# A change to a kernel

A Trainium2 kernel in raw Bass. Each change is traced through the code before it is run; then its result is given, and at the end why.

## The inputs

From the reference program:

~~~python
D_MODEL = 1024
BATCH = 1
SEQ = 1024
DEPTH = 2
DEC_BATCH = 8
DEC_SEQ = 4
PAST_LEN = 256
PAGE_SIZE = 128
N_A_LAYERS = DEPTH // 2
N_B_LAYERS = DEPTH - N_A_LAYERS
D_RNN = D_MODEL
N_RG_BLOCKS = 8
RG_BLOCK = D_RNN // N_RG_BLOCKS
RG_CONV_W = 4
RG_C = 8.0
HEAD_DIM = 64
N_HEADS = D_MODEL // (2 * HEAD_DIM)
D_K = N_HEADS * 2 * HEAD_DIM
D_V = N_HEADS * 2 * HEAD_DIM
ATTN_SCALE = HEAD_DIM ** -0.5
D_FF = 3 * D_MODEL
FFN_CONV_W = 3
N_BUCKETS = 32
MAX_DISTANCE = 128
Q_BLOCK = 128
EPS = 1e-6
NEG_INF = -1e30
kernel_name = 'yoco_rglru_diffattn_step'
~~~

The reference program's inputs, by name, type and shape:

~~~text
x_prompt: float32 [1, 1024, 1024]
x_sample: float32 [8, 4, 1024]
state_rglru_h: float32 [1, 8, 1024]
state_rglru_conv: float32 [1, 8, 3, 1024]
state_ffn_conv: float32 [2, 8, 2, 6144]
cache_k: float32 [20, 128, 8, 2, 64]
cache_v: float32 [20, 128, 8, 128]
page_table: int32 [8, 2]
rel_bias: float32 [32, 8]
norm_mix: float32 [2, 1024]
norm_ffn: float32 [2, 1024]
final_norm: float32 [1024]
rg_w_in: float32 [1, 1024, 2048]
rg_conv_w: float32 [1, 4, 1024]
rg_conv_b: float32 [1, 1024]
rg_w_a: float32 [1, 8, 128, 128]
rg_b_a: float32 [1, 1024]
rg_w_x: float32 [1, 8, 128, 128]
rg_b_x: float32 [1, 1024]
rg_lambda: float32 [1, 1024]
rg_w_out: float32 [1, 1024, 1024]
kv_norm: float32 [1024]
w_kv: float32 [1024, 2048]
attn_w_q: float32 [1, 1024, 1024]
lam_q1: float32 [1, 64]
lam_k1: float32 [1, 64]
lam_q2: float32 [1, 64]
lam_k2: float32 [1, 64]
attn_subln: float32 [1, 128]
attn_w_o: float32 [1, 1024, 1024]
ffn_w_up: float32 [2, 1024, 6144]
ffn_conv_w: float32 [2, 3, 6144]
ffn_conv_b: float32 [2, 6144]
ffn_w_down: float32 [2, 3072, 1024]
~~~

## The kernel

This version passes the check below. Parts that the changes do not touch are left out, as marked.

~~~python
from contextlib import ExitStack
import numpy as np
import concourse.bass as bass
from concourse import mybir
P = 128
D = 1024
KT = D // P
SEQ = 1024
NB, NS = 8, 4
TS = NB * NS
T = SEQ + TS
NCH = 3
CH = T // NCH
# ... lines 14 to 20 left out
FT = DFF // P
GROUPS = FT // 2
RW = 4
FW = 3
# ... lines 25 to 32 left out
U_A = U_F0 + F_UNITS
# ... lines 34 to 36 left out
A_RG = 0
A_OUT = A_RG + 4 * KT
A_A = A_OUT + KT
A_O = A_A + 2
# ... lines 41 to 50 left out
def accs_after():
# ... lines 52 to 57 left out
    return out + [A_O + o + 1 for o in range(KT)] + [None] * F_UNITS
AFTER = accs_after()
assert len(AFTER) == NU
def in_ffn(u):
    return U_F0 <= u < U_A or u >= U_F1
# ... lines 63 to 76 stand in the diff
    return range(4 * (f % 2), 4 * (f % 2) + 4)
def ffn_order():
    steps, ops, halves = [], [], []
    def down(g, outs):
# ... lines 81 to 92 left out
    return {e: n for n, e in enumerate(steps)}, {e: n for n, e in enumerate(ops)}, halves
RAW_PARTS = ("b11", "b21", "b12", "b22")
# ... lines 95 to 101 stand in the diff
        name = "dve_lo" if on_dve(op) else "op_lo"
        had[name] += 1
        out[op] = name, had[name]
    return out, had
LOW, LOWS = lows()
# ... lines 107 to 125 left out
    return units
UNIT = unit_places()
# ... lines 128 to 140 stand in the diff
        if half[0] == "d" and half[1] >= GROUPS - 2:
            b = 2 + half[2]
# ... lines 143 to 154 left out
def up_banks(f):
    return 3 if f % 2 else 0
# ... lines 157 to 164 left out
C_GMIX0, C_GFFN0, C_GKV, C_GMIX1, C_GFFN1, C_GOUT = (8 * i for i in range(6))
# ... lines 166 to 175 left out
LINE = SEQ + P
# ... lines 177 to 221 left out
def places():
    banks, turn, used, ring = {}, {}, [0] * 8, 0
# ... lines 224 to 230 left out
        banks[e], turn[e] = z, used[z]
# ... lines 232 to 234 left out
BANK, TURN = places()
FINAL = 5 * KT
FLO = (0, 400, 800)
# ... lines 238 to 246 left out
def program(nc, I, O, S):
# ... lines 248 to 250 left out
    with ExitStack() as ctx:
        top = [(nc.sbuf_base + 63) // 64 * 64]
        def at(name, shape, dt, offset):
            assert offset + 4 * int(np.prod(shape[1:])) <= nc.sbuf_usable_end, name
            return nc.alloc_sbuf_tensor_at(name, shape, dt, offset=offset)
# ... lines 256 to 260 left out
        X = sb("x", [P, KT, T])
# ... lines 262 to 264 left out
        XNH = sb("xn_hi", [P, KT, T], F32R)
        XNL = sb("xn_lo", [P, KT, T], F32R)
# ... lines 267 to 276 left out
        EPSC = sb("eps", [P, 1])
# ... lines 278 to 284 left out
        SUBG = sb("subln_scaled", [P, 1])
# ... lines 286 to 293 left out
        RINV = sb("inverse_rms", [P, T])
        l0 = top[0]
        LINEW = 1088
        Z = [sb(f"line{i}", [P, LINEW]) for i in range(7)]
# ... lines 298 to 324 left out
        def region(lo, hi):
# ... lines 326 to 340 left out
            (SLO if low else SHI)[s, j] = tiles_at[n](f"s{s}_{'lo' if low else 'hi'}{j}", [P, CH], F32R)
# ... lines 342 to 350 left out
        QHI, QLO, KHI, KLO = ([] for _ in range(4))
# ... lines 352 to 385 left out
        PS = ctx.enter_context(nc.psum_tensor("psum", [P, 8, 512], F32))
        def sem(name):
            return ctx.enter_context(nc.semaphore(name))
# ... lines 389 to 392 left out
        acc_done = sem("acc_done")
        acc_free = [sem("acc_free0"), sem("acc_free1")]
        sq_done, sum_done, sum_mm, root_done = (
            sem(n) for n in ("sq_done", "sum_done", "sum_mm", "root_done"))
# ... lines 397 to 406 left out
        rec_state, rec_tap, rec_used, xc_ready, xch_ready, xcl_ready, gel_ready, s_ready, exp_ready, sqrt_ready, h_done, y_done = (
            sem(n) for n in ("rec_state", "rec_tap", "rec_used", "xc_ready", "xch_ready", "xcl_ready",
# ... lines 409 to 415 stand in the diff
            def __init__(self, l):
                self.l = l
            def __getitem__(self, name):
                return FSEMS[name]
            def at(self, name, n):
                return FSEMS[name], n + self.l * FULL[name]
        FS = [Layer(0), Layer(1)]
# ... lines 423 to 445 left out
        rg_out = sem("rg_out")
# ... lines 447 to 452 left out
        block = ctx.enter_context(nc.Block())
        def col(c, n=None):
            return COL[:, c:c + 1] if n is None else COL[:, bass.ds(n + c, 1)]
# ... lines 456 to 463 left out
        def tile(region, k, i=None, m=1):
# ... lines 465 to 470 left out
        def val(base, i=None, m=0):
            return base if i is None else i * m + base
        def wait_acc(eng, a, i=None, m=0):
            eng.wait_ge(acc_done, val(a + 1, i, m))
        def wait_read(eng, a, i=None, m=0):
            eng.wait_ge(acc_free[a % 2], val(a // 2 + 1, i, m // 2))
        def wait_room(eng, a, i=None, m=0):
# ... lines 478 to 493 left out
        def wait_half(eng, l, half):
            b, n, _ = HALF[half]
# ... lines 496 to 505 stand in the diff
            return eng.tensor_tensor(out_lo, op_src(op), out_hi.bitcast(F32), ALU.subtract
                                     ).then_inc(FS[l][LOW[op][0]], 1)
        def op_src(op):
            if op[0] == "t2":
                return WSUM[:, :, :]
# ... lines 511 to 519 stand in the diff
            return line[:, FW - 1:FW - 1 + CH]
        def h_hi(f):
            return XNH[:, KT - 1, :] if f == FT - 1 else HHI[:, f % 3, :]
        def h_lo(f):
# ... lines 524 to 533 stand in the diff
            eng.wait_ge(ev_free[BANK[e]], TURN[e] + 1)
        def wait_weights_read(eng, g):
            for b in range(halves(g)):
                wait_event_read(eng, "w", g, b)
        def wait_raw(eng, n):
            if n == 0:
                eng.wait_ge(q0_ready, 1)
            elif n == 1:
                wait_read(eng, A_A + 1)
            else:
                eng.wait_ge(raw_done, 3 * (n - 1))
# ... lines 545 to 554 left out
        def _(sp):
# ... lines 556 to 612 left out
            def strip(h):
                line = S["line"][h:h + 1, P - 1:P - 1 + P * (LINE - 1)]
# ... lines 615 to 686 left out
        def _(pool):
# ... lines 688 to 703 left out
            def straight(lo, hi):
                for u in range(lo, hi):
                    split(u, AFTER[u - 2] if u >= 2 else 0)
# ... lines 707 to 713 left out
            def ffn(l, a_end):
                for op in OP:
                    if l and op[0] == "d" and op[1] == GROUPS - 1:
                        break
                    if OP[op] < EARLY:
                        pool.wait_ge(acc_done, a_end - 1)
                    if not on_dve(op):
                        low(l, op, op_hi(op), op_lo(op))
# ... lines 722 to 746 left out
            def split_scaled(n):
# ... lines 748 to 756 left out
                gain = C_GKV if n % 3 else C_GMIX1
# ... lines 758 to 766 left out
            def low_qk(n):
                h, k = divmod(n, 3)
                hi, lo = ((QHI, QLO), (KHI, KLO))[k]
# ... lines 770 to 790 left out
        def _(pe):
# ... lines 792 to 799 left out
            def unit(u, a, lows=None, release=False):
                pe.wait_ge(w_lo, whole(u))
                wait_room(pe, a)
                if lows is None and not release:
                    s = u % 2
                    for c in range(NCH):
                        cols = slice(c * CH, (c + 1) * CH)
# ... lines 807 to 813 left out
                for k in range(KT):
                    if lows is not None:
                        pe.wait_ge(nlo_done, lows + k + 1)
                    last = product(u % 2, k, a, XNH[:, k, :], XNL[:, k, :], k == 0, k == KT - 1)
                    if release and k < KT - 1:
# ... lines 819 to 825 stand in the diff
                    pe.wait_ge(line_read, 1)
                pe.wait_ge(sum_done, (KT - 1) * (r + 1))
                pe.matmul(PS[:, z, :], ONES[:, :], Z[2][:, 0:512], start=True, stop=True)
                pe.matmul(PS[:, z + 1, :], ONES[:, :], Z[2][:, 512:SEQ], start=True, stop=True)
                pe.matmul(PS[:, y, lo:lo + TS], ONES[:, :], Z[2][:, SEQ:T], start=True, stop=True
                          ).then_inc(sum_mm, 1)
            def bias_line():
                pe.wait_ge(root_done, 2)
# ... lines 834 to 902 left out
            def ffn(l, norm, a_end):
                q = FS[l]
                def block(z, op, k, hi, lo, start):
                    out = PS[:, z, 0:CH]
                    pe.matmul(out, op_hi(op)[:, k, :], hi, start=start, stop=False, skip_group_check=True)
                    pe.matmul(out, op_lo(op)[:, k, :], hi, start=False, stop=False, skip_group_check=True)
                    return pe.matmul(out, op_hi(op)[:, k, :], lo, start=False, stop=True, skip_group_check=True)
                def ready(op):
                    wait_low(pe, l, op)
                def straight(f, val):
                    if f:
                        pe.wait_ge(*q.at("k_read", 2 * f - 1 + val))
                    for k in range(KT):
# ... lines 916 to 923 stand in the diff
                def part(z, op, hi, lo, start):
                    ready(op)
                    for k in range(4):
                        last = block(z, op, k, hi[k], lo[k], start and k == 0)
                    last.then_inc(q["mm"], 1)
                def third(region, k0, c):
                    return [region[:, k0 + k, c * CH:(c + 1) * CH] for k in range(4)]
                def sums(s):
# ... lines 932 to 946 stand in the diff
                        elif f == 2:
                            pe.wait_ge(*q.at("a_read", 2))
                        else:
# ... lines 950 to 956 stand in the diff
                        pe.wait_ge(*q.at("copied", copies(f, "p5")))
                        s_ready(f, 4)
                        part(b, ("b22", f), *sums(4), False)
                    def p4():
# ... lines 961 to 968 stand in the diff
                        pe.wait_ge(*q.at("copied", copies(f, "p1")))
                        s_ready(f, 2)
                        part(a, ("t2", f), *sums(2), False)
                    def p7():
                        pe.wait_ge(*q.at("copied", copies(f, "p6")))
                        s_ready(f, 3)
# ... lines 975 to 997 stand in the diff
                def down(g, outs, pair_before):
                    for o in outs:
                        z, op = down_banks(g, o), ("d", g, o // 2)
                        n = outs_before(pair_before) + o - outs[0] + KT * (g == GROUPS - 1)
# ... lines 1002 to 1014 left out
                        for c in range(NCH):
                            for t in range(2):
                                k, f = 2 * (o % 2) + t, 2 * g + t
                                for w, r, first, end in ((op_hi(op), h_hi(f), t == 0, False),
                                                         (op_lo(op), h_hi(f), False, False),
                                                         (op_hi(op), h_lo(f), False, t == 1)):
                                    last = pe.matmul(PS[:, z + c, 0:CH], w[:, k, :], r[:, c * CH:(c + 1) * CH],
# ... lines 1022 to 1028 stand in the diff
                    down(GROUPS - 2, range(KT), FT - 1)
                    down(GROUPS - 1, range(KT), FT - 1)
            ffn(0, 1, A_OUT + KT)
            pe.wait_ge(*FS[0].at("x_read", KT * GROUPS - 1))
            unit(U_A, A_A, lows=2 * KT)
            pe.wait_ge(w_lo, whole(U_A + 1))
            pe.wait_ge(*FS[0].at("x_read", KT * GROUPS))
            wait_room(pe, A_A + 1)
            for k in range(KT):
                last = product((U_A + 1) % 2, k, A_A + 1, XNH[:, k, :], XNL[:, k, :], k == 0,
                               k == KT - 1)
                if k == 6:
                    pe.wait_ge(root_done, 4)
# ... lines 1042 to 1057 left out
            def fill(n):
                for j in range(pos[0], min(pos[0] + n, PRODUCTS)):
# ... lines 1060 to 1069 left out
                    s, cols = (U_A + m) % 2, slice(c * CH, (c + 1) * CH)
# ... lines 1071 to 1260 left out
            def final(n):
                c, o = final_piece(n)
                cols = final_cols(c)
                z = n % 6
                if n < 6:
                    f = FT - 2 + n // 3
                    what, done = (("a_read", 2 * f + 2), ("b_read", f + 1), ("c_read", f + 1))[n % 3]
# ... lines 1268 to 1286 left out
            def final_sums(c, z, line, first, end):
                n = FW_[c] // QUARTERS
                for j in range(QUARTERS):
                    lo = FLO[c] + n * j
# ... lines 1291 to 1324 left out
        def _(act):
            step = Steps(act, act_step)
            def square(r, k):
                if k >= 2:
                    act.wait_ge(sum_done, (KT - 1) * r + max(1, k - 2))
                act.activation(squares(r, k), X[:, k, :], ACT.Square).then_inc(sq_done, 1)
            def high(gain, k):
# ... lines 1332 to 1338 stand in the diff
                act.activation(RINV[:, SEQ:T], PS[:, y, lo:lo + TS], ACT.Sqrt, bias=EPSC[:, :],
                               scale=1.0 / D).then_inc(root_done, 1)
            def norm_after_units(l, r, a0, gain, released):
                q = FS[l]
                def base(j):
                    act.activation(STMP[j][:, 0], X[:, j, CH:2 * CH], ACT.Copy, scale=col(gain + j)
                                   ).then_inc(q["s_base"], 1)
                def s_high(j, s):
# ... lines 1347 to 1355 stand in the diff
                    if l and k == 4:
                        for s in range(2):
# ... lines 1358 to 1360 left out
                    if 4 <= k < KT - 2:
                        for s in (1, 2, 3):
                            s_high(k - 4, s)
# ... lines 1364 to 1385 stand in the diff
                act.activation(op_hi(op) if out is None else out, op_src(op), ACT.Copy).then_inc(FS[l]["op_hi"], 1)
            def top(l, op):
                if l and op[:2] == ("d", GROUPS - 1):
                    act.wait_ge(*FS[l].at("mm", STEP["p4", FT - 1] + 1))
                    wait_src(act, l, op)
                    weights_top(l, op, last_hi(op[2]))
                else:
                    act.wait_ge(*FS[l].at("mm", SLOT[op][1]))
                    wait_src(act, l, op)
                    weights_top(l, op)
# ... lines 1396 to 1408 stand in the diff
                act.wait_ge(sum_done, KT - 1)
                wait_acc(act, acc_rec(n))
                act.activation(as_acc((Z[1], Z[3])[n][:, 0:T]), acc(acc_rec(n)), ACT.Copy
                               ).then_inc(acc_free[acc_rec(n) % 2], 1)
            def bias_line():
                act.wait_ge(line_mm, 1)
                act.activation(BLN[:, 0:SEQ].rearrange("h (c n) -> h c n", c=2), PS[0:NH, 6:8, :],
                               ACT.Copy, scale=-1.0).then_inc(line_read, 1)
# ... lines 1417 to 1539 left out
            def ffn(l):
# ... lines 1541 to 1547 left out
                def tap(f, v):
# ... lines 1549 to 1553 left out
                    act.activation((Z[6], Z[3])[v][:, 0:m], Z[4 + v][:, 0:m], ACT.Identity,
                                   scale=col(w), bias=col(w + FW * 2 * FT)).then_inc(q["tap_done"], 1)
# ... lines 1556 to 1558 left out
                def high_h(f):
# ... lines 1560 to 1562 left out
                    elif f >= 3:
                        act.wait_ge(*q.at("mm", STEP["d", (f - 3) // 2, KT - 1] + 1))
                    act.activation(h_hi(f), Z[2][:, 0:T], ACT.Copy).then_inc(q["hh_ready"], 1)
                def before_next(f):
                    if half_down(f):
# ... lines 1568 to 1571 left out
                        top(l, ("b21", f + 1))
                        tap(f, 1)
                        top(l, ("t1", f + 1))
                        gelu(f)
# ... lines 1576 to 1590 stand in the diff
                    late = not half_down(f - 1)
                    if late:
                        tap(f - 1, 1)
                    if f > 1:
                        act.wait_ge(*q.at("hl_ready", f - 1 if late else f))
# ... lines 1596 to 1632 left out
            act.activation(RT[0:32 * NCH, :], PS[0:32 * NCH, 6, 0:CH], ACT.Sqrt, bias=EPSC[0:32 * NCH, :],
                           scale=1.0 / D).then_inc(root_done, 2)
# ... lines 1635 to 1675 left out
            def weights_back(g):
# ... lines 1677 to 1679 left out
                for half in range(halves(g)):
                    e = ("w", g, half)
                    wait_event(act, *e)
                    lo, hi = 512 * half, min(n, 512 * half + 512)
# ... lines 1684 to 1833 left out
        def _(dve):
            step = Steps(dve, dve_step)
            MUL, ADD, SUB = ALU.mult, ALU.add, ALU.subtract
# ... lines 1837 to 1867 left out
            def add_square(r, k):
                if k:
                    dve.wait_ge(sq_done, KT * r + k + 1)
                    if k > 1:
                        dve.wait_ge(sum_done, (KT - 1) * r + k - 1)
                    dve.tensor_tensor(Z[2][:, 0:T], squares(r, 0) if k == 1 else Z[2][:, 0:T],
                                      squares(r, k), ADD).then_inc(sum_done, 1)
# ... lines 1875 to 2066 left out
            def weight_low(l, op):
                dve.wait_ge(*FS[l].at("op_hi", OP[op] + 1))
                low_part(dve, l, op, op_hi(op), op_lo(op))
            def first_sums(l, f):
                q = FS[l]
                first = raw(("b11", f))
                wait_low(dve, l, ("b11", f))
# ... lines 2074 to 2093 stand in the diff
                def s_sums(j):
                    t = STMP[j]
                    def scaled(k, c):
                        return X[:, k, c * CH:(c + 1) * CH], col(gain + k)
                    dve.wait_ge(*q.at("s_base", j + 1))
                    dve.scalar_tensor_tensor(t[:, 1], *scaled(j + 4, 1), t[:, 0], MUL, ADD).then_inc(q["s_sum"], 1)
                    dve.wait_ge(*q.at("s_sum", 4 * j + 1))
                    dve.scalar_tensor_tensor(t[:, 2], *scaled(j, 0), t[:, 1], MUL, SUB).then_inc(q["s_sum"], 1)
                    dve.scalar_tensor_tensor(t[:, 3], *scaled(j, 0), t[:, 0], MUL, SUB).then_inc(q["s_sum"], 1)
                    dve.wait_ge(*q.at("s_sum", 4 * j + 3))
                    dve.scalar_tensor_tensor(t[:, 0], *scaled(j + 4, 0), t[:, 2], MUL, ADD).then_inc(q["s_sum"], 1)
                def s_low(j, s):
# ... lines 2106 to 2123 stand in the diff
                            dve.wait_ge(kv_out[s], outs_by(3 * NH - 2 + s))
                    if 4 <= k < KT - 2:
# ... lines 2126 to 2152 stand in the diff
                dve.wait_ge(fin_done, n + 1)
                dve.tensor_tensor(x, PS[:, n % 6, 0:FW_[c]], x, ADD).then_inc(fin_read, 1)
            def x_add(l, g, o):
                dve.wait_ge(*FS[l].at("mm", STEP["d", g, o] + 1))
# ... lines 2157 to 2168 stand in the diff
                    dve.tensor_tensor(line[:, h0 + 2 * CH:h0 + SEQ], PS[:, z, 0:left], RINV[:, 2 * CH:SEQ], MUL)
                    dve.tensor_tensor(samples(line, h0)[:, :, h0:h0 + NS],
                                      PS[:, z, left:CH].rearrange("p (b s) -> p b s", b=NB),
                                      RINV[:, SEQ:T].rearrange("p (b s) -> p b s", b=NB), MUL
                                      ).then_inc(q["k_read"], 1)
                def gate_first(f):
# ... lines 2175 to 2181 stand in the diff
                def value_first(f):
                    line = Z[4][:, h0:h0 + CH]
                    dve.wait_ge(*q.at("copied", copies(f, "p6")))
                    dve.wait_ge(*q.at("mm", STEP["p3", f] + 1))
                    dve.tensor_tensor(line, line, PS[:, up_banks(f) + 1, 0:CH], ADD).then_inc(q["b_read"], 1)
                def value_second(f):
                    line = Z[4][:, h0 + CH:h0 + 2 * CH]
                    dve.wait_ge(*q.at("copied", copies(f, "p5")))
                    dve.wait_ge(*q.at("mm", STEP["p7", f] + 1))
                    dve.tensor_tensor(line, line, PS[:, up_banks(f), 0:CH], ADD).then_inc(q["a_read"], 1)
                def value_scaled(f):
                    dve.wait_ge(*q.at("b_read", f + 1))
                    dve.wait_ge(*q.at("a_read", 2 * f + 1))
                    both = Z[4][:, h0:h0 + 2 * CH]
                    step(dve.tensor_tensor(both, both, RINV[:, 0:2 * CH], MUL))
                def gate_second(f):
# ... lines 2198 to 2203 stand in the diff
                def conv_start(f, v):
                    dve.wait_ge(*q.at("tap_done", 2 * f + 1 + v))
                    conv_first(Z[4 + v], (Z[6], Z[3])[v], taps(f, v), None, FW - 1)
                def conv_end(f, v):
                    src, tmp, w = Z[4 + v], (Z[6], Z[3])[v], taps(f, v)
                    n = LINE_END
                    dve.scalar_tensor_tensor(tmp[:, 0:n], src[:, h0:h0 + n], w[h0], tmp[:, 0:n], MUL, ADD
                                             ).then_inc(q["gc_ready" if v else "vc_ready"], 1)
                    c = v * FT + f
                    dve.tensor_copy(FTAIL[:, c, 0, :], src[:, SEQ:SEQ + FW - 1])
                    dve.tensor_copy(FTAIL[:, c, 1:NB + 1, :],
                                    samples(src, FW - 1)[:, :, NS:NS + FW - 1]).then_inc(q["u_used"], 1)
# ... lines 2216 to 2224 left out
                def low_h(f):
                    dve.wait_ge(*q.at("hh_ready", f + 1))
                    dve.wait_ge(*q.at("hf_ready", f + 1))
                    dve.tensor_tensor(h_lo(f), Z[2][:, 0:T], h_hi(f).bitcast(F32), SUB).then_inc(q["hl_ready"], 1)
                def outs(*at):
                    for o in at:
                        if f < FT - 1:
                            x_add(l, (f - 2) // 2, 4 * (f % 2) + o)
                        elif l:
                            final_add(2 * o)
                            final_add(2 * o + 1)
                        else:
# ... lines 2237 to 2267 stand in the diff
                    gate_second(f)
                    if f < FT - 1 and not half_down(f):
                        for v in range(2):
                            conv_start(f, v)
# ... lines 2272 to 2281 stand in the diff
                    if f < FT - 1:
                        first_sums(l, f + 1)
                        weight_low(l, ("b21", f + 1))
                    outs(2)
                    gated(f)
                    outs(3)
                    if f < FT - 1:
                        fourth_sum(l, f + 1)
                        low_h(f)
# ... lines 2291 to 2297 stand in the diff
                    low_plain(2 * KT, k - 1)
            low_plain(2 * KT, KT - 1)
            for k in range(KT):
                add_square(2, k)
            dve.wait_ge(*FS[0].at("tail_out", 16))
# ... lines 2303 to 2308 left out
            dve.wait_ge(root_done, 6)
            dve.reciprocal(RT[0:32 * NCH, :], RT[0:32 * NCH, :]).then_inc(third_ready, 1)
# ... lines 2311 to 2317 left out
            def low_first(n):
                hi, lo = ((QHI, QLO), (KHI, KLO))[n]
# ... lines 2320 to 2335 left out
            def evac_chunks(upto):
                for q in range(taken[0], upto):
                    m, c = divmod(q, NCH)
                    n = m + 2
                    cols = slice(c * CH, (c + 1) * CH)
# ... lines 2341 to 2454 left out
            def output_low(h, half):
                z = BANK["ot", h, half]
                cols = slice(512 * half, 512 * (half + 1))
# ... lines 2458 to 2508 left out
            dve.scalar_tensor_tensor(XNL[:, :, SEQ:T], OSM[:, :, :], SUBG[:, :],
                                     XNH[:, :, SEQ:T].bitcast(F32), MUL, SUB).then_inc(osl_done, 1)
# ... lines 2511 to 2513 left out
            scaled(NH - 1)
            for half in range(2):
# ... lines 2516 to 2523 stand in the diff
                if o > 1:
                    dve.wait_ge(fin_sum, (KT - 1) * c + o - 1)
                dve.tensor_tensor(Z[2][:, cols], Z[0 if o == 1 else 2][:, cols], Z[o % 2][:, cols], ADD
# ... lines 2527 to 2530 left out
            def final_out(c, lo, hi):
                cols = final_cols(c)
# ... lines 2533 to 2603 left out
def kernel(x_prompt, x_sample, state_rglru_h, state_rglru_conv, state_ffn_conv, cache_k, cache_v,
# ... lines 2605 to 2622 left out
    def cols(*vectors):
# ... lines 2624 to 2649 left out
    I = {k: nc.dram_tensor(f"in_{k}", v.shape, dt.from_np(v.dtype), kind="ExternalInput").ap()
         for k, v in inputs.items()}
    O = {k: nc.dram_tensor(f"out_{k}", s, dt.float32, kind="ExternalOutput").ap()
         for k, s in _OUTPUTS.items()}
    S = {k: nc.dram_tensor(f"scratch_{k}", s, dt.float32, kind="Internal").ap()
# ... lines 2655 to 2671 left out
~~~

## The check

Each version is built for the chip and then run in the instruction-level simulator with its race detector on. The run must end, and the outputs must be finite and agree with the reference within bounds. A version can fail by a data race, a semaphore race, a deadlock, NaN or inf, wrong values, a read of memory that it has not written, or a refusal by the build. The simulator fills memory that was never written with NaN and refuses most reads of bytes that still belong to an earlier tile.

## Change 1, to the kernel above

~~~diff
--- before.py
+++ after.py
@@ -63,14 +63,16 @@
 def whole(u):
     return u + 1 if u < U_F0 else u + 1 - F_UNITS
 ROUND = ("k1a", "k1b", "p1", "p5", "p2", "p6", "p3", "p7", "k2a", "k2b", "p4")
-FIRST_ROUND = ("k1a", "k1b", "p1", "p2", "k2a", "k2b", "p6", "p5", "p7", "p3", "p4")
+FIRST_ROUND = ("g1", "g2", "v1", "v2")
 WEIGHTS = ("b11", "b21", "t1", "t2", "b22", "t3", "b12", "t4")
-FIRST_WEIGHTS = ("b11", "b21", "b12", "b22", "t2", "t1", "t3", "t4")
+FIRST_WEIGHTS = ("b11", "b21", "b12", "b22")
 EARLY = 2
 def round_of(f):
     return ROUND if f else FIRST_ROUND
 def done_at(w, f):
-    return dict(b11="p1", b21="p2", t1="p5", t2="p6", b22="k2b" if f else "p3", t3="p7", b12="k2a", t4="p4")[w]
+    if f == 0:
+        return dict(b11="g1", b21="g2", b12="v1", b22="v2")[w]
+    return dict(b11="p1", b21="p2", t1="p5", t2="p6", b22="k2b", t3="p7", b12="k2a", t4="p4")[w]
 def half_down(f):
     return 2 <= f < FT - 2
 def half_outs(f):
@@ -95,7 +97,7 @@
 RAW_BUFS = 6
 STEP, OP, HALVES = ffn_order()
 def on_dve(op):
-    return op[0] in ("b11", "b21") and op[1] > 0 or op == ("b12", 0)
+    return op[0] in ("b11", "b21") and op[1] > 0
 def lows():
     had, out = dict(op_lo=0, dve_lo=0), {}
     for op in OP:
@@ -128,13 +130,13 @@
 assert len(UNIT) == F_UNITS
 def half_over(half):
     what, n = half[0], half[1]
-    if what == "d":
+    if what == "d" or n == 0:
         return [LOW[half]]
-    return {"b11": [LOW["t3", n]], "b21": [LOW["t4", n]], "b12": [LOW["b12", n], ("t3_sum", n + 1)],
-            "b22": [LOW["b22", n], ("t3_sum", n + 1)]}[what]
+    return {"b11": [LOW["t3", n]], "b21": [LOW["t4", n]], "b12": [LOW["b12", n], ("t3_sum", n)],
+            "b22": [LOW["b22", n], ("t3_sum", n)]}[what]
 def half_rank(half):
     what, n = half[0], half[1]
-    return OP[half if what == "d" else (dict(b11="t3", b21="t4", b12="b12", b22="t3")[what], n)]
+    return OP[half if what == "d" or n == 0 else (dict(b11="t3", b21="t4", b12="b12", b22="t3")[what], n)]
 def raw_halves():
     held, loads, out = [None] * RAW_BUFS, [0] * RAW_BUFS, {}
     for half in HALVES:
@@ -409,7 +411,7 @@
                              "gel_ready", "s_ready", "exp_ready", "sqrt_ready", "h_done", "y_done"))
         FULL = dict(u_state=2 * FT, u_used=2 * FT, tap_done=2 * FT, vc_ready=FT, gc_ready=FT, gg_ready=FT, hf_ready=FT,
                     hh_ready=FT, hl_ready=FT, tail_out=16, op_hi=len(OP), op_lo=LOWS["op_lo"], dve_lo=LOWS["dve_lo"], mm=len(STEP),
-                    w_sums=2 * FT, t3_sum=FT, t4_sum=FT, xh=KT, xl=KT, s_base=4, s_sum=16, s_hi=16, s_lo=16, copied=3 * FT,
+                    w_sums=2 * (FT - 1), t3_sum=FT - 1, t4_sum=FT - 1, xh=KT, xl=KT, s_base=4, s_sum=16, s_hi=16, s_lo=16, copied=3 * (FT - 1),
                     k_read=2 * FT, a_read=2 * FT, b_read=FT, c_read=FT, x_read=KT * GROUPS)
         FSEMS = {n: sem(n) for n in FULL}
         class Layer:
@@ -496,10 +498,8 @@
             eng.wait_ge(x_or_half_in[b], 16 * (1 + l * HALF_LOADS[b] + n))
         def wait_whole(eng, u):
             eng.wait_ge(w_in[u % 2], 16 * ((whole(u) + 1) // 2))
-        def first_copy(f):
-            return Z[2][:, 0:CH] if f else Z[5][:, FW - 1:FW - 1 + CH]
         def copies(f, step):
-            return 3 * f + 1 + (("p1", "p5", "p6") if f else ("p1", "p6", "p5")).index(step)
+            return 3 * (f - 1) + 1 + ("p1", "p5", "p6").index(step)
         def wait_low(eng, l, op):
             eng.wait_ge(*FS[l].at(*LOW[op]))
         def low_part(eng, l, op, out_hi, out_lo):
@@ -511,9 +511,9 @@
             return raw(op if op[0] == "d" else (dict(t1="b11", t3="b11", t4="b21").get(op[0], op[0]), op[1]))
         def wait_src(eng, l, op):
             if op[0] in ("t1", "t2"):
-                eng.wait_ge(*FS[l].at("w_sums", 2 * op[1] + int(op[0][1])))
+                eng.wait_ge(*FS[l].at("w_sums", 2 * (op[1] - 1) + int(op[0][1])))
             elif op[0] in ("t3", "t4"):
-                eng.wait_ge(*FS[l].at(op[0] + "_sum", op[1] + 1))
+                eng.wait_ge(*FS[l].at(op[0] + "_sum", op[1]))
             else:
                 wait_half(eng, l, op)
         def first_third(line):
@@ -524,10 +524,6 @@
             return XNL[:, KT - 1, :] if f == FT - 1 else HLO[:, f % 3, :]
         def squares(r, k):
             return Z[(3, 6)[k % 2] if r % 2 else k % 2][:, 0:T]
-        def ends(region, k):
-            if k >= KT // 2:
-                return region[:, k, :]
-            return region[:, k, :].rearrange("p (c t) -> p c t", c=NCH)[:, 0:NCH:2, :]
         def wait_event(eng, *e):
             eng.wait_ge(ev_done, EV[e] + 1)
         def wait_event_read(eng, *e):
@@ -819,7 +815,7 @@
                         last.then_inc(xn_free, 1)
                 last.then_inc(acc_done, 1)
             def norm_sum(r):
-                z, y, lo = (6, 2, CH) if r == 0 else (3, 5, 0)
+                z, y, lo = (6, 2, CH) if r == 0 else (3, 5, CH)
                 if r:
                     pe.wait_ge(root_done, 2 * r)
                 if r == 1:
@@ -916,8 +912,6 @@
                         op = (("b12", "b22") if val else ("b11", "b21"))[k // 4], f
                         if k % 4 == 0:
                             ready(op)
-                        if f == 0 and not val:
-                            pe.wait_ge(*q.at("xl", k + 1))
                         last = block(6 + val, op, k % 4, XNH[:, k, 2 * CH:T], XNL[:, k, 2 * CH:T], k == 0)
                         if k % 4 == 3:
                             last.then_inc(q["mm"], 1)
@@ -932,15 +926,13 @@
                     return [SHI[s, j] if s == 4 else SHI[s, j][:, :] for j in range(4)], [
                         SLO[s, j] if s == 4 else SLO[s, j][:, :] for j in range(4)]
                 def s_ready(f, s):
-                    if f == 0:
+                    if f == 1:
                         pe.wait_ge(*q.at("s_lo", S_AT[3, s]))
                 def pair(f):
                     a = up_banks(f)
                     b, c = a + 1, a + 2
                     def p1():
-                        if f == 0:
-                            wait_read(pe, a_end - 2)
-                        elif f == 1:
+                        if f == 1:
                             pe.wait_ge(root_done, 2 * norm + 2)
                         elif half_down(f - 1):
                             pe.wait_ge(*q.at("x_read", outs_before(f) - 1))
@@ -950,7 +942,9 @@
                             pe.wait_ge(*q.at("x_read", outs_before(f)))
                         part(a, ("b11", f), third(XNH, 0, 0), third(XNL, 0, 0), True)
                     def p2():
-                        if f == 2:
+                        if f == 1:
+                            pe.wait_ge(*q.at("b_read", 1))
+                        elif f == 2:
                             pe.wait_ge(*q.at("c_read", 1))
                         part(c, ("b21", f), third(XNH, 4, 0), third(XNL, 4, 0), True)
                     def p3():
@@ -961,8 +955,6 @@
                         pe.wait_ge(*q.at("a_read", 2 * f + 1))
                         part(a, ("t4", f), third(XNH, 4, 1), third(XNL, 4, 1), False)
                     def p5():
-                        if f == 2:
-                            pe.wait_ge(*q.at("b_read", 1))
                         s_ready(f, 1)
                         part(b, ("t1", f), *sums(1), True)
                     def p6():
@@ -975,23 +967,30 @@
                         part(a, ("t3", f), *sums(3), False)
                     straight(f, 0)
                     p1()
-                    if f == 0:
-                        p2()
-                        straight(f, 1)
-                        wait_read(pe, a_end - 1)
-                        norm_sum(norm)
-                        p6()
-                        p5()
-                        p7()
-                        p3()
-                    else:
-                        p5()
-                        p2()
-                        p6()
-                        p3()
-                        p7()
-                        straight(f, 1)
+                    p5()
+                    p2()
+                    p6()
+                    p3()
+                    p7()
+                    straight(f, 1)
                     p4()
+                def first_pair():
+                    wait_read(pe, a_end - 2)
+                    for val, banks in ((0, (0, 1, 6)), (1, (2, 5, 7))):
+                        if val:
+                            wait_read(pe, a_end - 1)
+                            norm_sum(norm)
+                        for k in range(KT):
+                            op = (("b12", "b22") if val else ("b11", "b21"))[k // 4], 0
+                            if k % 4 == 0:
+                                ready(op)
+                            if not val:
+                                pe.wait_ge(*q.at("xl", k + 1))
+                            for c, z in enumerate(banks):
+                                cols = slice(c * CH, (c + 1) * CH)
+                                last = block(z, op, k % 4, XNH[:, k, cols], XNL[:, k, cols], k == 0)
+                            if k % 4 == 3:
+                                last.then_inc(q["mm"], 1)
                 def free_of_pair(f):
                     for what, n in (("a_read", 2 * f + 2), ("b_read", f + 1), ("c_read", f + 1)):
                         pe.wait_ge(*q.at(what, n))
@@ -1022,7 +1021,10 @@
                                                      start=first, stop=end)
                         last.then_inc(q["mm"], 1)
                 for f in range(FT):
-                    pair(f)
+                    if f == 0:
+                        first_pair()
+                    else:
+                        pair(f)
                     if half_down(f):
                         down((f - 2) // 2, half_outs(f), f)
                 if l == 0:
@@ -1332,7 +1334,7 @@
                 act.activation(XNH[:, k, :], X[:, k, :], ACT.Copy, scale=col(gain + k)
                                ).then_inc(nhi_done, 1)
             def root(r):
-                z, y, lo = (6, 2, CH) if r == 0 else (3, 5, 0)
+                z, y, lo = (6, 2, CH) if r == 0 else (3, 5, CH)
                 act.wait_ge(sum_mm, r + 1)
                 act.activation(RINV[:, 0:SEQ].rearrange("p (b t) -> p b t", b=2), PS[:, z:z + 2, :],
                                ACT.Sqrt, bias=EPSC[:, :], scale=1.0 / D).then_inc(root_done, 1)
@@ -1347,9 +1349,8 @@
                     act.wait_ge(*q.at("s_sum", 4 * j + s))
                     out = SHI[s, j] if s == 4 else SHI[s, j][:, :]
                     act.activation(out, STMP[j][:, s % 4], ACT.Copy).then_inc(q["s_hi"], 1)
-                def ends_high(k):
-                    act.activation(ends(XNH, k), ends(X, k), ACT.Copy, scale=col(gain + k)
-                                   ).then_inc(q["xh"], 1)
+                def row_high(k):
+                    act.activation(XNH[:, k, :], X[:, k, :], ACT.Copy, scale=col(gain + k)).then_inc(q["xh"], 1)
                 for k in range(KT - 1):
                     wait_read(act, a0 + k)
                     square(r, k)
@@ -1364,22 +1365,24 @@
                 base(3)
                 for k in range(KT - 1):
                     act.wait_ge(xn_free, KT - 1 + released + k + 1)
-                    ends_high(k)
-                for s in (1, 2, 3):
-                    s_high(2, s)
+                    row_high(k)
                 wait_read(act, a0 + KT - 1)
-                ends_high(KT - 1)
+                square(r, KT - 1)
+                row_high(KT - 1)
                 for op in (("b12", 0), ("b22", 0)):
                     act.wait_ge(acc_done, a0 + KT)
                     wait_src(act, l, op)
                     weights_top(l, op)
-                square(r, KT - 1)
+                for s in (1, 2, 3):
+                    s_high(2, s)
                 for s in (2, 1, 3):
                     s_high(3, s)
+                top(l, ("b11", 1))
+                top(l, ("b21", 1))
+                root(r)
+                act.wait_ge(*q.at("mm", STEP["v1", 0] + 1))
                 for j in range(4):
                     s_high(j, 4)
-                first_products(l)
-                root(r)
             def weights_top(l, op, out=None):
                 if OP[op] == EARLY:
                     act.wait_ge(*FS[l].at("op_lo", EARLY))
@@ -1396,13 +1399,8 @@
             def copied(l, f, step):
                 act.wait_ge(*FS[l].at("mm", STEP[step, f] + 1))
                 z = up_banks(f) + (step == "p5")
-                to = {"p1": first_copy(f), "p5": Z[4][:, FW - 1 + CH:FW - 1 + 2 * CH], "p6": Z[4][:, FW - 1:FW - 1 + CH]}
+                to = {"p1": Z[2][:, 0:CH], "p5": Z[4][:, FW - 1 + CH:FW - 1 + 2 * CH], "p6": Z[4][:, FW - 1:FW - 1 + CH]}
                 act.activation(to[step], PS[:, z, 0:CH], ACT.Copy).then_inc(FS[l]["copied"], 1)
-            def first_products(l):
-                top(l, ("t2", 0))
-                copied(l, 0, "p1")
-                top(l, ("t1", 0))
-                top(l, ("t3", 0))
             act.wait_ge(pool_const, 4)
             act.activation(CARRY[:, 10:11], EPSC[:, :], ACT.Copy)
             def raw(n):
@@ -1576,15 +1574,13 @@
                         top(l, ("t2", f + 1))
                         high_h(f)
                     elif f + 1 < FT:
-                        top(l, ("b11", f + 1))
-                        top(l, ("b21", f + 1))
+                        if f:
+                            top(l, ("b11", f + 1))
+                            top(l, ("b21", f + 1))
                         top(l, ("t1", f + 1))
                         tap(f, 0)
                         top(l, ("t2", f + 1))
                 state(0, 0)
-                copied(l, 0, "p6")
-                copied(l, 0, "p5")
-                top(l, ("t4", 0))
                 state(0, 1)
                 before_next(0)
                 for f in range(1, FT):
@@ -2074,20 +2070,20 @@
                 wait_half(dve, l, ("b12", f))
                 wait_half(dve, l, ("b22", f))
                 dve.tensor_tensor(first, raw(("b12", f)), first, SUB).then_inc(q["w_sums"], 1)
-                if f:
+                if f > 1:
                     wait_low(dve, l, ("t2", f - 1))
-                    dve.wait_ge(*q.at("t4_sum", f))
-                dve.wait_ge(*q.at("w_sums", 2 * f + 1))
+                    dve.wait_ge(*q.at("t4_sum", f - 1))
+                dve.wait_ge(*q.at("w_sums", 2 * f - 1))
                 dve.tensor_tensor(WSUM[:, :, :], first, raw(("b22", f)), SUB).then_inc(q["w_sums"], 1)
             def third_sum(l, f):
                 q = FS[l]
                 wait_low(dve, l, ("t1", f))
-                dve.wait_ge(*q.at("w_sums", 2 * f + 2))
+                dve.wait_ge(*q.at("w_sums", 2 * f))
                 dve.tensor_tensor(raw(("b11", f)), raw(("b22", f)), raw(("b12", f)), SUB).then_inc(q["t3_sum"], 1)
             def fourth_sum(l, f):
                 q = FS[l]
                 wait_low(dve, l, ("b21", f))
-                dve.wait_ge(*q.at("w_sums", 2 * f + 2))
+                dve.wait_ge(*q.at("w_sums", 2 * f))
                 dve.tensor_tensor(raw(("b21", f)), WSUM[:, :, :], raw(("b21", f)), ADD).then_inc(q["t4_sum"], 1)
             def norm_after_units(l, r, a0, gain):
                 q = FS[l]
@@ -2106,18 +2102,14 @@
                     dve.wait_ge(*q.at("s_hi", S_AT[j, s]))
                     hi, lo = (SHI[s, j], SLO[s, j]) if s == 4 else (SHI[s, j][:, :], SLO[s, j][:, :])
                     dve.tensor_tensor(lo, STMP[j][:, s % 4], hi.bitcast(F32), SUB).then_inc(q["s_lo"], 1)
-                def ends_low(k):
+                def row_low(k):
                     dve.wait_ge(*q.at("xh", k + 1))
-                    dve.scalar_tensor_tensor(ends(XNL, k), ends(X, k), col(gain + k), ends(XNH, k).bitcast(F32),
+                    dve.scalar_tensor_tensor(XNL[:, k, :], X[:, k, :], col(gain + k), XNH[:, k, :].bitcast(F32),
                                              MUL, SUB).then_inc(q["xl"], 1)
                 for k in range(KT - 1):
                     add_to_x(a0 + k, k)
                     if k == 0:
                         weights_low((U_OUT if a0 == A_OUT else U_O) + 2)
-                    if k == KT - 2:
-                        if l == 0:
-                            dve.wait_ge(rg_out, 32)
-                        first_sums(l, 0)
                     add_square(r, k)
                     if l and k == 4:
                         for s in range(2):
@@ -2126,27 +2118,27 @@
                         s_sums(k - 4)
                         for s in (1, 2, 3):
                             s_low(k - 4, s)
-                ends_low(0)
-                ends_low(1)
+                row_low(0)
+                row_low(1)
                 s_sums(2)
-                for k in range(2, KT - 2):
-                    ends_low(k)
+                for k in range(2, KT - 1):
+                    row_low(k)
                 add_to_x(a0 + KT - 1, KT - 1)
-                ends_low(KT - 2)
-                ends_low(KT - 1)
                 s_sums(3)
+                add_square(r, KT - 1)
+                row_low(KT - 1)
                 for s in (1, 2, 3):
                     s_low(2, s)
-                weight_low(l, ("b12", 0))
-                add_square(r, KT - 1)
                 for s in (2, 1, 3):
                     s_low(3, s)
-                third_sum(l, 0)
-                for j in range(4):
-                    s_low(j, 4)
-                fourth_sum(l, 0)
+                weight_low(l, ("b11", 1))
+                if l == 0:
+                    dve.wait_ge(rg_out, 32)
+                first_sums(l, 1)
+                weight_low(l, ("b21", 1))
                 inverse(r)
-            norm_after_units(0, 1, A_OUT, C_GFFN0)
+                return s_low
+            first_lows = norm_after_units(0, 1, A_OUT, C_GFFN0)
             def final_add(n):
                 c, o = final_piece(n)
                 x = X[:, o, final_cols(c)]
@@ -2157,12 +2149,12 @@
                 z = down_banks(g, o)
                 dve.tensor_tensor(as_acc(X[:, o, :]), PS[:, z:z + 3, 0:CH], as_acc(X[:, o, :]), ADD
                                   ).then_inc(FS[l]["x_read"], 1)
-            def ffn(l):
+            def ffn(l, s_low):
                 q = FS[l]
                 h0, left = FW - 1, SEQ - 2 * CH
                 def plain_third(f, v):
                     line = Z[4 + v]
-                    dve.wait_ge(*q.at("mm", STEP["k1b" if v else "k2b", f] + 1))
+                    dve.wait_ge(*q.at("mm", STEP[("k1b" if v else "k2b") if f else ("g2" if v else "v2"), f] + 1))
                     if f:
                         dve.wait_ge(*q.at("u_used", 2 * f - 1 + v))
                     z = 7 - v
@@ -2175,7 +2167,7 @@
                     line = Z[5][:, h0:h0 + CH]
                     dve.wait_ge(*q.at("copied", copies(f, "p1")))
                     dve.wait_ge(*q.at("mm", STEP["p2", f] + 1))
-                    dve.tensor_tensor(line, first_copy(f), PS[:, up_banks(f) + 2, 0:CH], ADD
+                    dve.tensor_tensor(line, Z[2][:, 0:CH], PS[:, up_banks(f) + 2, 0:CH], ADD
                                       ).then_inc(q["c_read"], 1)
                     dve.wait_ge(*q.at("c_read", f + 1))
                     step(dve.tensor_tensor(line, line, RINV[:, 0:CH], MUL))
@@ -2198,6 +2190,11 @@
                     dve.wait_ge(*q.at("mm", STEP["p4", f] + 1))
                     dve.tensor_tensor(Z[5][:, h0 + CH:h0 + 2 * CH], PS[:, up_banks(f), 0:CH], RINV[:, CH:2 * CH],
                                       MUL).then_inc(q["a_read"], 1)
+                def first_thirds(v, banks, read):
+                    dve.wait_ge(*q.at("mm", STEP["g2" if v else "v2", 0] + 1))
+                    for c in range(2):
+                        dve.tensor_tensor(Z[4 + v][:, h0 + c * CH:h0 + (c + 1) * CH], PS[:, banks[c], 0:CH],
+                                          RINV[:, c * CH:(c + 1) * CH], MUL).then_inc(q[read[c]], 1)
                 def taps(f, v):
                     c = C_FW + l * NFC + v * FT + f
                     return [col(c + j * 2 * FT) for j in range(FW + 1)]
@@ -2237,31 +2234,32 @@
                             x_add(l, GROUPS - 2, o)
                 step(dve.memset(Z[4][:, 0:FW - 1], 0.0))
                 step(dve.memset(Z[5][:, 0:FW - 1], 0.0))
-                for f in range(FT):
-                    late = f > 0 and not half_down(f - 1)
+                plain_third(0, 1)
+                first_thirds(1, (0, 1), ("a_read", "a_read"))
+                for j in range(4):
+                    s_low(j, 4)
+                first_thirds(0, (2, 5), ("c_read", "b_read"))
+                plain_third(0, 0)
+                fourth_sum(l, 1)
+                for v in range(2):
+                    conv_start(0, v)
+                    conv_end(0, v)
+                for f in range(1, FT):
+                    late = not half_down(f - 1)
                     plain_third(f, 1)
-                    if f:
-                        third_sum(l, f)
+                    third_sum(l, f)
                     gate_first(f)
                     if late:
                         gated(f - 1)
-                    if f == 0:
-                        plain_third(f, 0)
-                        value_second(f)
-                        value_first(f)
-                        value_scaled(f)
-                    else:
-                        if late:
-                            low_h(f - 1)
-                        value_first(f)
-                        value_second(f)
-                        value_scaled(f)
+                        low_h(f - 1)
+                    value_first(f)
+                    value_second(f)
+                    value_scaled(f)
                     ahead = f + 1 < FT and not half_down(f)
                     if ahead:
                         weight_low(l, ("b11", f + 1))
                         first_sums(l, f + 1)
-                    if f:
-                        plain_third(f, 0)
+                    plain_third(f, 0)
                     if ahead:
                         weight_low(l, ("b21", f + 1))
                         fourth_sum(l, f + 1)
@@ -2272,10 +2270,13 @@
                             conv_end(f, v)
                         continue
                     conv_start(f, 0)
-                    conv_end(f, 0)
-                    outs(0)
                     if f < FT - 1:
+                        conv_end(f, 0)
+                        outs(0)
                         weight_low(l, ("b11", f + 1))
+                    else:
+                        outs(0)
+                        conv_end(f, 0)
                     conv_start(f, 1)
                     outs(1)
                     conv_end(f, 1)
@@ -2291,7 +2292,7 @@
                     else:
                         low_h(f)
                         outs(4, 5, 6, 7)
-            ffn(0)
+            ffn(0, first_lows)
             for k in range(KT):
                 x_add(0, GROUPS - 1, k)
                 if k:
@@ -2516,8 +2517,8 @@
                 output_low(NH - 1, half)
             low_written(NH - 1)
             dve.wait_ge(x_back, 16)
-            norm_after_units(1, 3, A_O, C_GFFN1)
-            ffn(1)
+            last_lows = norm_after_units(1, 3, A_O, C_GFFN1)
+            ffn(1, last_lows)
             def final_sum(c, o):
                 cols = final_cols(c)
                 dve.wait_ge(fin_sq, KT * c + o + 1)
~~~

### Trace

1. Hunks in order.
 - `FIRST_ROUND`, `FIRST_WEIGHTS`, `done_at`: f=0 becomes four steps g1, g2, v1, v2 with four weight ops.
 - `on_dve`: the low part of ("b12",0) moves from DVE to Pool, so `op_lo` and `dve_lo` are renumbered.
 - `half_over`, `half_rank`: raw halves of n=0 are released by their own low part; `t3_sum` is indexed from f=1.
 - `FULL`, `copies`, `wait_src`: counts of `w_sums`, `t3_sum`, `t4_sum`, `copied` shrink by one f.
 - `first_copy` and `ends` removed.
 - `norm_sum` and `root`: for r>0 the sample sum stays in bank 5 but moves from columns 0:32 to CH:CH+32.
 - PE: `first_pair` uses banks 0, 1, 6 for gate and 2, 5, 7 for value; p1 loses its f=0 branch, p2 gains a wait at f=1, and the `s_ready` waits shift to f=1.
 - ACT: whole-row highs, new order of `square`, `s_high`, `top`, `root`, and a wait on v1 before the fourth sums.
 - DVE: whole-row lows, `first_sums(l,1)` before `inverse`, `first_thirds`, fourth-sum lows in `ffn`, `conv_end` and `outs(0)` swapped for the last f.

2. Counting of `mm` and weights. For f=0 `first_pair` increments `mm` at k=3 and k=7 of each val: g1, g2, v1, v2. That gives four increments, matching four steps. `ready` is called at k=0 and k=4 with b11, b21, then b12, b22, the order of `FIRST_WEIGHTS`. `EARLY` is 2, so b12 is OP 2 and its top waits for `op_lo` 2, which Pool makes after b11 and b21. No cycle arises there, because Pool's early ops wait only on `acc_done`, the loads of their raw halves and their highs.

3. Do the sum counters line up at f=1? `first_sums(l,1)` gives `w_sums` 1, then waits `2*f-1` = 1, then gives 2. t1 waits 1, t2 waits 2, `third_sum(1)` waits 2 and gives `t3_sum` 1, and t3 waits 1. At f=2, `t4_sum` is waited at 1 and `w_sums` at 3. The last f waits `t3_sum` FT-1, equal to `FULL`. Copies at f=1 are 1, 2, 3, and at the last f they end at 3(FT-1). Layer 1 offsets agree.

4. Reads of the f=0 results. `plain_third(0,1)` takes bank 6 after g2. `first_thirds(1,(0,1),...)` gives `a_read` 1 and 2. After v2, bank 2 gives `c_read` 1, bank 5 gives `b_read` 1, and bank 7 gives `k_read` 2. The f=1 products use banks 3, 4, 5: p1 waits `root_done` 4 (norm=1) and p2 into bank 5 waits `b_read` 1. At f=2, bank 2 is covered by `c_read` 1 and banks 0 and 1 by `a_read` 2, through `pe.wait_ge(*q.at("a_read", 2))`. Totals of 2FT, FT and FT still hold.

5. Normalised rows. PE at k waits `xl` k+1, and `row_low` follows `xh` k+1, so the whole row is written before g1 reads it. The value products come later on PE and read the same rows. The fourth sums on ACT wait `STEP["v1", 0] + 1`; by then all reads of rows 0..3 by g1 and v1 are complete. Where SHI[4,j] lies is in a left-out line. The low of the fourth sum waits its high.

6. Does `square(r, KT-1)` before `row_high(KT-1)` close a loop? It follows `wait_read(act, a0 + KT - 1)`. DVE runs `add_to_x(a0+7, 7)`, `s_sums(3)`, `add_square(r,7)`, `row_low(7)`. The `s_base` for j=3 is issued before these on ACT. PE needs `xl` 8 for g2, and nothing ahead of it needs g2. No loop is visible.

7. Which accesses share bank 5? PE runs `wait_read(pe, a_end - 1)`, then `norm_sum(norm)`. With r=1 it writes banks 3 and 4 in full and `PS[:, 5, 352:384]`, with `.then_inc(sum_mm, 1)`. Directly afterwards, in the same val=1 pass, come the value products with banks (2, 5, 7): c=1 writes `PS[:, 5, 0:352]` for k=0..7, three matmuls each. The columns 0:352 and 352:384 are disjoint. `start=True` at k=0 clears bits and not data, so the sums survive as bytes.

8. ACT reads that sum in `root(r)`: `act.wait_ge(sum_mm, r + 1)`, then banks 3 and 4, then `PS[:, y, lo:lo + TS]` with y=5, lo=352. Is the read ordered with the value products? `sum_mm` orders only the sum matmul before the read. PE waits `root_done` 2 inside `norm_sum`, which is the earlier norm. Its next wait on this root is in p1 of f=1, after all of v1 and v2. Between `norm_sum` and the end of v2 stand only `ready(("b12",0))` and `ready(("b22",0))`, whose tops ACT issues well before `root(r)`. So PE may start bank 5 writes while ACT reads bank 5.

9. Could ACT instead be held until v2 is over? ACT waits v1 explicitly only after `root(r)`. Ahead of `root(r)` stand `top(l, ("b11", 1))` and `top(l, ("b21", 1))`, which wait `SLOT[op][1]`. The slot count is left out. With four slots they wait g1 and g2; with three, g2 and v1. In both cases the v2 writes to bank 5 remain unordered with the root. Only two slots would make b21 wait for v2. The explicit wait on v1 placed after `root(r)` would then be redundant, which speaks against two slots. No printed line establishes the safe order.

10. The old order differs on exactly this point. After `norm_sum`, f=0 went on with p6, p5, p7, p3 and p4 in banks 0, 1 and 2 only, and bank 5 was first written by f=1's p2, after `root_done`. The Trainium skill's PSUM page says two engines on one bank and one quadrant at once collide, disjoint columns included, and that guarding by address is not enough. The matmuls and the root both span all 128 partitions. Moving `lo` to CH separates addresses and leaves the bank shared.

11. Is the overlap real in time? The value pass is 72 matmuls of 352 columns, 24 of them in bank 5, and starts right behind the sum matmul. The root's first activation over 1024 columns takes about a microsecond, and the bank 5 read follows it. That falls inside the value pass. The same pattern repeats for r=3 in layer 1.

12. Remaining places. The raw `conv_end`/`outs(0)` swap at the last f touches Z[4] and X with separate waits. `tap(0, v)` has its waits left out; `k_read` 2 and `a_read` 2 follow the value and gate lines respectively in DVE order. `RINV` is formed by `inverse(r)`, whose body is left out, before `plain_third(0,1)` on DVE. In `first_thirds`, both operands are one PSUM and one SBUF tensor, which is legal.

13. Weighing: the counters, bank reuse and row coverage hold in the printed lines. The one unclosed access is ACT's root read in bank 5 against PE's value products in bank 5. It involves no wrong bytes by address, so values would stay right where only addresses are compared, but it is a PSUM bank conflict that no semaphore orders. The forecast is a data race, with uncertainty about slot waits and how finely the check looks at a bank.

Verdict before the run: it fails with a data race (chance of passing: 27 in 100).

### Result

The version failed with a data race.

~~~text
RaceCondition: Single-core race (core 0)
READ(x_49) without proper synchronization with prior op WRITE(x_49) which is DVE instruction #295, but this READ is only synchronized with DVE instructions through #288.
Prior Instruction I-25862 : DVE TensorTensor wait:S[acc_done]>=40 out=[dt.float32@x_49_set+7392:[[8448, 128], [1, 1056]]] in=[dt.float32@psum_set+1536:[[4096, 128], [512, 3], [1, 352]], dt.float32@x_49_set+7392:[[8448, 128], [1, 1056]]] op=AluOpType.add  update:S[acc_free1]++1
Current Instruction I-25864 : DVE TensorScalarPtr wait:S[s_base]>=4 out=[dt.float32@s_tmp3_104_set+352:[[1408, 128], [1, 352]]] in=[dt.float32@x_49_set+7744:[[8448, 128], [1, 352]], dt.float32@columns_56_set+15:[[497, 128], [1, 1]], dt.float32@s_tmp3_104_set:[[1408, 128], [1, 352]]] op0=AluOpType.mult reverse0=False op1=AluOpType.add reverse1=False apply_transpose=False is_tensor_scalar_addr=False is_scalar_tensor_tensor=True is_tensor_tensor_scan=False negate_second_output=False  update:S[s_sum]++1
~~~

## Trying a fix

The message names two DVE instructions. #295 is `add_to_x(a0 + KT - 1, KT - 1)`: it waits `acc_done` 40, so a is 39, writes `X` from element 7392 = 7 × 1056, and increments `acc_free1`. The unordered read at 7744 = 7392 + 352 is the middle third of the same row, `scaled(j + 4, 1)` in `s_sums(3)`. Its wait, `s_base` 4, comes from ACT's `base(3)`, issued before `wait_read(act, a0 + KT - 1)`, so it proves nothing about row 7. The old code ran `ends_low(KT - 1)` in between, whose `xh` wait carried that write's completion. The change moved the row's low part behind `s_sums(3)`. A repair needs completion of #295 before the read: `wait_read` for a0 + KT - 1, on `acc_free1` at 20. The earlier `s_sums` calls stand behind `add_square` or `row_low` waits that cover rows 4, 5 and 6.

~~~diff
--- before.py
+++ after.py
@@ -2125,4 +2125,5 @@
                     row_low(k)
                 add_to_x(a0 + KT - 1, KT - 1)
+                wait_read(dve, a0 + KT - 1)
                 s_sums(3)
                 add_square(r, KT - 1)
~~~

The wait needs only the increment of the DVE add just before it, so it adds no cycle and changes no count; both layers share the line. `row_low(KT - 1)` and `add_square(r, KT - 1)` keep their own waits. What may still show is hidden behind the first stop: the root's bank 5 read beside the value products, disjoint by address, the left-out waits of `tap(0, v)`, or an overlap of `STMP` with a line. A pass is somewhat likelier than not. Chance of passing: 60 in 100.

The patched version failed with a data race.

~~~text
PsumBankConflict: PSUM bank conflict (core 0): Activation READ(psum) and the earlier PE WRITE(psum) both use PSUM bank 5, partitions 0-31, and nothing orders them: the earlier instruction is PE instruction #1967 and engine Activation is only synchronized with PE instructions through #1952. Two engines may not access one 2048-byte PSUM bank within the same 32-partition quadrant at the same time, reads included and whether or not their bytes overlap (here partitions 0-127 on PE and 0-127 on Activation): the bank is one single-ported RAM per partition and the hardware does not arbitrate. On trn2 the NEFF runs to completion and NRT reports TRAINIUM_NC_ERROR_TYPE_PSUM_COLLISION (NRT_EXEC_COMPLETED_WITH_ERR, code 1004), a colliding read can return corrupted data and a colliding Activation or DVE write is mostly dropped; measured for every pairing of a PE write, an Activation read or write and a DVE read or write in one block, clean across quadrants and across banks. Order the two with a semaphore wait, or put them on different banks. (neuron-cc's scheduler fences such pairs, in a pass conc
~~~

### A second try, on top of the first

The run shows that the first cause was right and its patch sufficed: the race on `X` is gone, and a fault that it hid now shows. Steps 7 to 10 of the trace found it. The message, cut at its end, names an Activation read and PE instruction #1967, a write, both on bank 5; Activation is synchronized with PE only through #1952. The read is likely `root(r)` on `PS[:, y, lo:lo + TS]` with y = 5, and the write a value product of `first_pair` at c = 1. PE can wait for both root activations, `root_done` 2r + 2, before the value pass. Banks 0 to 7 are all taken there. Since `root(r)` stands behind two `top` calls whose slot waits are left out and might need v1, it is safer to move it ahead of them. `norm_sum` serves both layers, so one wait covers r = 1 and r = 3.

~~~diff
--- before.py
+++ after.py
@@ -981,4 +981,5 @@
                             wait_read(pe, a_end - 1)
                             norm_sum(norm)
+                            pe.wait_ge(root_done, 2 * norm + 2)
                         for k in range(KT):
                             op = (("b12", "b22") if val else ("b11", "b21"))[k // 4], 0
@@ -1378,7 +1379,7 @@
                 for s in (2, 1, 3):
                     s_high(3, s)
+                root(r)
                 top(l, ("b11", 1))
                 top(l, ("b21", 1))
-                root(r)
                 act.wait_ge(*q.at("mm", STEP["v1", 0] + 1))
                 for j in range(4):
~~~

All bank 5 products now follow ACT's last read of the sum. The new risk is a cycle, but `root(r)` needs only `sum_mm`, which follows g2, and g2 needs rows and weights made before the moved tops. Counts stay, since each root adds two to `root_done`. The sums of order 4 still wait for v1 after the root. A third fault may remain in left-out lines, such as the waits of `tap(0, v)` or the places of `STMP`. Chance of passing: 73 in 100.

The patched version passed the check.

The run confirms that both patches together cure both faults, though not on a chip. The wait holds hardly more than it must. PE issues the products in loop order, and only the three c = 0 products of k = 0, into bank 2, stand before the first product into bank 5; every later one stands behind it in any case. Moving `root(r)` ahead of the tops is a precaution against the left-out slot waits; its need is not proven.

## Why change 1 failed

Two rules decide. DVE queue order does not make a same-engine read-after-write safe: the first message and the Trainium skill's Vector page say so. PSUM needs order by bank and quadrant, not by address; before the change, f=1's p1 wait on the root came ahead of any bank 5 product. The first race's harm on a chip is unclear: the page's stale `tensor_copy` hit the writer's last ≈32 bf16 columns, this read the middle third.

The trace in hindsight. The forecast was right, and its cause was a real fault, but the second one: the first run stopped at row 7 of X, and the second confirmed the bank 5 conflict of steps 7 to 11. Step 6 listed `add_to_x(a0+7, 7)`, `s_sums(3)` but tested them only for a loop. Step 13, "The one unclosed access is ACT's root read": false, the `s_sums(3)` read was unclosed too. Step 10, "in banks 0, 1 and 2 only": after `norm_sum` the old p6, p5, p7, p3 and p4 use banks 0 and 1. Step 9 rested on the left-out slot count.

To carry over. When blocks on one Vector queue are reordered, check for each read of a freshly written row which wait proves that write complete, including waits that reached it only through another engine in a block now moved or removed. When a PSUM tile moves to another bank, check each other engine's access to that bank in the same 32-partition quadrants, disjoint columns included.
